# A change to a kernel

A Trainium2 kernel in raw Bass. Each change is traced through the code before it is run; then its result is given, and at the end why.

## The inputs

From the reference program:

~~~python
D_MODEL = 1024
BATCH = 1
SEQ = 128
DEPTH = 2
DEC_BATCH = 1
DEC_SEQ = 512
PAST_LEN = 128
GRID_W = 64
N_ATT_LAYERS = (DEPTH + 1) // 2
N_SSD_LAYERS = DEPTH // 2
EPS = 1e-6
MIX_W = D_MODEL
DA_HEADS = 4
DA_HD = 64
DA_QK_W = DA_HEADS * 2 * DA_HD
DA_V_W = DA_HEADS * 2 * DA_HD
POOL_W = MIX_W - DA_V_W
POOL_WINDOWS = (2, 4, 8, 16)
POOL_GROUPS = 4
POOL_GC = POOL_W // POOL_GROUPS
ATT_IN_W = 2 * DA_QK_W + DA_V_W + POOL_W
Q_BLOCK = 128
ROPE_THETA = 10000.0
ROPE_NF = DA_HD // 4
SSD_DI = 2 * D_MODEL
SSD_HEADDIM = 64
SSD_HEADS = SSD_DI // SSD_HEADDIM
SSD_GROUPS = 4
SSD_STATE = 128
SSD_CONV = 3
SSD_CHUNK = 128
SSD_XBC_W = SSD_DI + 2 * SSD_GROUPS * SSD_STATE
SSD_IN_W = SSD_DI + SSD_XBC_W + 2 * SSD_HEADS
D_FF = 2816
FFN_CONV = 3
kernel_name = "hybrid_diffusion_diffattn_pool_ssd_step"
~~~

The reference program's inputs, by name, type and shape:

~~~text
x_prompt: float32 [1, 128, 1024]
x_sample: float32 [1, 512, 1024]
cache_k: float32 [1, 1, 128, 4, 2, 64]
cache_v: float32 [1, 1, 128, 4, 128]
state_ssm_fwd: float32 [1, 1, 32, 64, 128]
state_ssm_bwd: float32 [1, 1, 32, 64, 128]
c: float32 [1, 1024]
c_ctx: float32 [1024]
ada_w: float32 [2, 1024, 6144]
ada_b: float32 [2, 6144]
norm_mix_g: float32 [2, 1024]
norm_ffn_g: float32 [2, 1024]
att_w_in: float32 [1, 1024, 2048]
att_lambda: float32 [1, 4, 64]
att_subln_g: float32 [1, 128]
pool_w: float32 [1, 4, 128, 128]
pool_scale: float32 [1, 512]
att_w_out: float32 [1, 1024, 1024]
ssd_w_in: float32 [1, 1024, 5184]
ssd_conv_w: float32 [1, 3, 3072]
ssd_conv_b: float32 [1, 3072]
ssd_dt_bias: float32 [1, 2, 32]
ssd_a_log: float32 [1, 2, 32]
ssd_d: float32 [1, 32]
ssd_norm_g: float32 [1, 2048]
ssd_w_out: float32 [1, 2048, 1024]
ffn_w_up: float32 [2, 1024, 5632]
ffn_conv_w: float32 [2, 3, 5632]
ffn_conv_b: float32 [2, 5632]
ffn_w_down: float32 [2, 2816, 1024]
final_norm_g: float32 [1024]
~~~

## The kernel

This version passes the check below. Parts that the changes do not touch are left out, as marked.

~~~python
import math
from contextlib import ExitStack
import numpy as np
import concourse.bass as bass
from concourse import mybir
F32 = mybir.dt.float32
F32R = mybir.dt.float32r
ALU = mybir.AluOpType
ACT = mybir.ActivationFunctionType
AXX = mybir.AxisListType.X
P = 128
D = 1024
KD = D // P
NP_, NS = 128, 512
W = NP_ + 1 + NS + 1
# ... lines 16 to 18 left out
CHUNKS = 1 + NS // P
# ... lines 20 to 25 left out
DI = 2048
GROUPS = 4
GH = 8
EPS = 1e-6
# ... lines 30 to 33 left out
T_E = T_F0 + FFN_TILES
T_O = T_E + 40
T_F1 = T_O + 16
T_END = T_F1 + FFN_TILES
A_B, A_E, A_O = T_B, T_E, T_O
A_F1 = A_O + 8
END = 229344
def chunk_col(c):
    return 0 if c == 0 else S0 + (c - 1) * P
# ... lines 43 to 54 left out
    after = {}
    def put(t, q, *ev):
        after.setdefault((t, q), []).append(ev)
# ... lines 58 to 109 left out
def ssd_schedule():
    after = {}
    def put(e, q, *ev):
        after.setdefault((e, q), []).append(ev)
# ... lines 114 to 116 left out
    for g in range(GROUPS):
# ... lines 118 to 123 left out
        slots = [(b + 7 + i // 2, i % 2) for i in range(0, 40)]
        for i, c in enumerate((4, 3, 2, 0)):
            put(*slots[i], "csb", g, c)
        for c in range(CHUNKS):
            at = (3, 6, 10, 13, 16)[c]
            put(*slots[at], "cb", g, c)
            if c < 4:
                put(*slots[at], "csf", g, c)
            put(*slots[at + 2], "yd", g, c)
            if c:
                put(*slots[at + 3], "yo", g, c)
# ... lines 135 to 142 stand in the diff
            out.append(("mm", e, q))
            out += sorted(after.pop((e, q), []), key=lambda ev: ev[1])
# ... lines 145 to 153 left out
G_AT = {ev: i + 1 for i, ev in enumerate(ev for ev in ATT if ev[0] in ("rbO", "pool"))}
# ... lines 155 to 160 left out
class Steps:
    def __init__(self, eng, sem):
        self.eng, self.sem, self.n, self.off = eng, sem, 0, 0
    def __call__(self, instruction):
        instruction.then_inc(self.sem, 1)
        self.n += 1
    def wait(self):
        self.eng.wait_ge(self.sem, self.off + self.n)
# ... lines 169 to 176 left out
def build(nc, A, O):
    with ExitStack() as ctx:
        base = -(-nc.sbuf_base // 32) * 32
        top = [base]
        def at(name, shape, dt, offset):
            t = nc.alloc_sbuf_tensor_at(name, shape, dt, offset=offset)
            return t, offset + -(-4 * int(np.prod(shape[1:])) // 32) * 32
# ... lines 184 to 186 left out
        def phase(start, end=END):
# ... lines 188 to 201 left out
        ones = fixed("ones", [P, P])
# ... lines 203 to 207 left out
        small = fixed("small", [P, 64])
        dtb_bc = fixed("dtb_bc", [P, 64])
        a_bc = fixed("a_bc", [P, 64])
        d_bc = fixed("d_bc", [P, 32])
        h_at = top[0]
# ... lines 213 to 218 stand in the diff
        yg, _ = at("yg", [P, 2 * KD, W], F32, g_at)
        dt_T, _ = at("dt_T", [64, W], F32, g_at)
        y_lo, _ = at("y_lo", [P, 2 * KD, W], F32R, g_at)
        ada0 = [at(f"ada0_{i}", [P, KD, 2 * P], F32, g_at + i * KD * 2 * P * 4)[0] for i in range(5)]
        ada0_lo = [at(f"ada0_lo{i}", [P, KD, 2 * P], F32R, g_at + i * KD * 2 * P * 4)[0] for i in range(5)]
# ... lines 224 to 228 left out
        ada1 = [fixed("ada1_0", [P, KD, 2 * P]), at("ada1_1", [P, KD, 2 * P], F32, END - 3 * ada_size)[0]]
        ada1_lo = [at(f"ada1_lo{i}", [P, KD, 2 * P], F32R, (ada_at, END - 3 * ada_size)[i])[0] for i in range(2)]
        ada_hi = [at(f"ada_hi{i}", [P, KD, 2 * P], F32R, END - (2 - i) * ada_size)[0] for i in range(2)]
        x_at = top[0]
        xT = fixed("xT", [P, KD, W])
        rest_at = top[0]
        a = phase(rest_at)
        sq = [a(f"sq{i}", [P, W]) for i in range(2)]
        diag = a("diag", [P, CHUNKS, P])
        tn = [a(f"tn{i}", [P, W]) for i in range(2)]
# ... lines 239 to 244 stand in the diff
        a("_pad_d", [P, CHUNKS, P])
        for _i in range(2):
# ... lines 247 to 278 left out
        bT = [a(f"bT{i}", [P, W]) for i in range(2)]
# ... lines 280 to 287 stand in the diff
        st_b = a("st_b", [P, 4, 512])
# ... lines 289 to 309 left out
        def bank(b, n=512, o=0):
            return ps[:, 512 * b + o:512 * b + o + n]
        def sem(name):
            return ctx.enter_context(nc.semaphore(name))
        raw_in = [sem(f"raw_in{i}") for i in range(4)]
        ada0_in = [sem(f"ada0_in{i}") for i in range(5)]
        ada1_in = [sem("ada1_in0"), sem("ada1_in1")]
        consts_in, par_dma, x_dma, bcast_in, wdt_in, ones_done = (sem(n) for n in
                                                       ("consts_in", "par_dma", "x_dma", "bcast_in", "wdt_in", "ones_done"))
        x_spilled, x_back, rope_in, ck_dma, cv_dma0, cv_dma1 = (sem(n) for n in (
            "x_spilled", "x_back", "rope_in", "ck_dma", "cv_dma0", "cv_dma1"))
        inv_in = sem("inv_in")
        k_stored, v_stored, acs_stored, st_in_dma, st_stored, fg_in = (sem(n) for n in (
            "k_stored", "v_stored", "acs_stored", "st_in_dma", "st_stored", "fg_in"))
        R_in, R_used = [sem("R_in0"), sem("R_in1")], sem("R_used")
        w_hi_done, w_split, mm_done = sem("w_hi_done"), sem("w_split"), sem("mm_done")
        acc_free_dve, acc_free_act = sem("acc_free_dve"), sem("acc_free_act")
        dve_step, act_step = sem("dve_step"), sem("act_step")
        par_ps, par_done, svec_done, memset_done, xt_ps, xt_done, wdt_hi_done, lam_e = (sem(n) for n in (
            "par_ps", "par_done", "svec_done", "memset_done", "xt_ps", "xt_done", "wdt_hi_done", "lam_e"))
# ... lines 330 to 335 stand in the diff
        qkv_raw, q_roped, k_roped, v_done, smax, pexp, att_a = (sem(n) for n in (
            "qkv_raw", "q_roped", "k_roped", "v_done", "smax", "pexp", "att_a"))
        aT_done, o_copied, o_sqd, o_ms, o_root, o_dg, o_n, o_hi, pool_in, pool_y, pool_hi, g_ready = (sem(n) for n in (
            "aT_done", "o_copied", "o_sqd", "o_ms", "o_root", "o_dg", "o_n", "o_hi", "pool_in", "pool_y", "pool_hi",
            "mix_ready"))
        ffn_id, ffn_silu, hm_done, ffn_hi, f_ready = (sem(n) for n in ("ffn_id", "ffn_silu", "hm_done", "ffn_hi",
                                                                       "ffn_ready"))
        dtT_mm, dtT_copied, dt_xb, dt_exp, da_done, acs_mm, acs_done, tot_w, acs_exp, wst_done, acsT_ps, acsT_done = (
            sem(n) for n in ("dtT_mm", "dtT_copied", "dt_xb", "dt_exp", "da_done", "acs_mm", "acs_done", "tot_w", "acs_exp",
                             "wst_done", "acsT_ps", "acsT_done"))
        ssd_mm, ssd_free_act, ssd_free_dve = sem("ssd_mm"), sem("ssd_free_act"), sem("ssd_free_dve")
        conv_id, conv_silu, zs_done, tok_done, xw_done, st_done, seg_done, seg_exp, cbm_done, W_done, y_done = (
            sem(n) for n in ("conv_id", "conv_silu", "zs_done", "tok_done", "xw_done", "st_done", "seg_done",
                             "seg_exp", "cbm_done", "W_done", "y_done"))
        st_copied, yg_done = sem("st_copied"), sem("yg_done")
        yn_hi, y_ready, y_sqd, y_ss, yr_ms, yr_root, yr_dg, yr_rb, yr_done = (sem(n) for n in (
            "yn_hi", "y_ready", "y_sqd", "y_ss", "yr_ms", "yr_root", "yr_dg", "yr_rb", "yr_done"))
        fin_ps, fin_y, so_x, da_read, pmat_in = sem("fin_ps"), sem("fin_y"), sem("so_x"), sem("da_read"), sem("pmat_in")
        y_stored = [sem("y_stored0"), sem("y_stored1")]
        block = ctx.enter_context(nc.Block())
        def pcol(name, i=0):
            return par[:, PARAM_AT[name] + i:PARAM_AT[name] + i + 1]
# ... lines 358 to 363 stand in the diff
        acc_ends, count = [], {"act": 0, "dve": 0}
# ... lines 365 to 369 left out
            acc_ends.append((who, count[who]))
# ... lines 371 to 376 stand in the diff
        def ssd_end(key):
# ... lines 378 to 385 left out
        def ssd_col(e):
            kind, m = ssd_tile(e)
            return m * P if kind == "z" else DI + m * P
# ... lines 389 to 399 left out
        def ada_bufs(s, half=None):
# ... lines 401 to 404 left out
        def ada_landed(s, half=None):
# ... lines 406 to 410 left out
        def _(sp):
# ... lines 412 to 468 left out
            sp.dma_start(wdt[:, :, :], w_ssd[:, :, DI + 3072:DI + 3072 + 64]).then_inc(wdt_in, 16)
# ... lines 470 to 474 left out
            sp.dma_start(scr_x, xT[:, :, :]).then_inc(x_spilled, 16)
# ... lines 476 to 511 left out
            sp.dma_start(xT[:, :, :], scr_x).then_inc(x_back, 16)
# ... lines 513 to 580 left out
            for e in range(40):
                load(e % 4, T_E + e, w_ssd[:, :, ssd_col(e):ssd_col(e) + P])
                if e == 3:
                    sp.wait_ge(acc_free_dve, dve_accs(A_E - 1))
                    sp.dma_start(scr_x, xT[:, :, :]).then_inc(x_spilled, 16)
# ... lines 586 to 602 left out
            sp.dma_start(xT[:, :, :], scr_x).then_inc(x_back, 16)
# ... lines 604 to 619 left out
        def _(pool):
            nc.gpsimd.memset(ones[:, :], 1.0).then_inc(ones_done, 1)
# ... lines 622 to 643 left out
        def _(pe):
            mm, tr = nc.tensor.matmul, nc.tensor.transpose
# ... lines 646 to 662 left out
            def ada_step(s, half=None):
                _, hi, lo, _ = ada_bufs(s, half)
# ... lines 665 to 667 left out
                for k in range(KD):
                    if k:
                        mm(bank(6, 2 * P)[0:2, :], svec4[:, k, 0:2], lo[:, k, :], start=False, stop=False)
                    ins = mm(bank(6, 2 * P)[0:4, :], svec4[:, k, :], hi[:, k, :], start=k == 0, stop=k == KD - 1)
                    if not k:
                        mm(bank(6, 2 * P)[0:2, :], svec4[:, k, 0:2], lo[:, k, :], start=False, stop=False)
                ins.then_inc(ada_mm, 1)
            def ada_turn(s, half=None, b=5):
                row = ada_bufs(s, half)[3]
                pe.wait_ge(ada_rows, s + 1)
                if not (isinstance(s, int) and s == 0):
                    pe.wait_ge(mod_done, s)
# ... lines 680 to 691 stand in the diff
                return mm(bank(pair + 1), ones[:, :], src[:, 1:CHUNKS, :], start=True, stop=True)
            def norm_rb(n):
# ... lines 694 to 704 left out
            for k in range(KD):
                if k >= 2:
                    pe.wait_ge(xt_done, k - 1)
                b = 4 if k % 2 == 0 else 2
                for c in range(CHUNKS):
# ... lines 710 to 718 stand in the diff
            ada_turn(7, b=0)
            norm_rb(0)
# ... lines 721 to 726 left out
            for ev in ATT:
                kind = ev[0]
                if kind == "mm":
                    _, t, q = ev
# ... lines 731 to 738 left out
                if kind == "S":
                    _, h, j = ev
# ... lines 741 to 772 left out
                elif kind == "T":
                    _, h, j = ev
# ... lines 775 to 779 left out
                elif kind == "PV":
                    _, h, j = ev
# ... lines 782 to 800 left out
                elif kind == "pool":
# ... lines 802 to 804 left out
                    for half, cols in enumerate(HALVES):
                        ins = mm(bank(b, HALF, 512 - HALF) if half == 0 else bank(b + 1, W - HALF), pmat[:, g, :],
                                 pooled[:, cols], start=True, stop=True)
                ins.then_inc(att_mm, 1)
            def out_tile(m, slot, t, n, ready=None):
                begin(t, m + A_B if isinstance(m, int) else None)
# ... lines 811 to 813 left out
            for m in range(8):
                out_tile(m, m % 2, T_B + m, 1, mix_wait if m == 0 else None)
                for s in ADA_B[m]:
# ... lines 817 to 826 stand in the diff
                for p, (m0, n) in enumerate(PARTS):
                    tp, ap = t0 + 2 * m0 + 8 * p, a0 + 2 * m0 + 8 * p
                    s0 = ADA_F + 16 * p
                    def pair(i, peeled, ada):
                        for half in range(2):
                            t = tp + 2 * i + half
                            pe.wait_ge(w_split, t + 1)
                            pe.wait_ge(acc_free_dve, dve_accs(ap) + 2 * i + half - 2)
                            steps(t, half, half, h_hi, h_lo, range(KD),
                                  ready=h_wait(n_) if peeled and p == 0 and half == 0 else None
# ... lines 837 to 852 left out
                    td, ad = tp + 2 * n, ap + 2 * n
                    def down(i, peeled):
                        for half in range(2):
                            t = td + 2 * i + half
                            pe.wait_ge(w_split, t + 1)
# ... lines 858 to 878 stand in the diff
                pe.wait_ge(y_ready, k + 1)
                part = k // KD
                for half in range(2):
                    if k % KD == 0:
                        pe.wait_ge(w_split, T_O + 2 * part + half + 1)
                    if k == 0:
                        pe.wait_ge(*acc_free(A_O + half - 2))
                    ins = steps(None, half, half, y_hi, y_lo, (k % KD,), k_of=lambda _: k, first=part == 0,
# ... lines 887 to 896 stand in the diff
                    who, n = SSD_END[u - 4]
                    pe.wait_ge(ssd_free_act if who == "act" else ssd_free_dve, n)
                return 4 + u % 4
            for ev in SSD:
                kind = ev[0]
                if kind == "mm":
                    _, e, q = ev
# ... lines 904 to 928 left out
                if kind == "sum":
                    pe.wait_ge(da_done, 1)
                    b = ssd_begin(ev + (0,))
                    for c in range(CHUNKS):
                        for d_, m_ in enumerate((m_le, m_ge)):
                            ins = mm(bank(b, 32, 64 * c + 32 * d_), m_, da3[:, c, 32 * d_:32 * d_ + 32], start=True,
# ... lines 935 to 937 left out
                    mm(bank(b, 320), ones[:, :], da, start=True, stop=True).then_inc(ssd_mm, 1)
                    continue
                if kind == "acsT":
                    pe.wait_ge(acs_done, 1)
                    for i in range(2):
                        b = ssd_begin(ev + (i,))
                        for c in (range(4) if i == 0 else (4,)):
                            ins = tr(bank(b, P, P * (c % 4))[0:64, :], acs[:, c, :], ident)
# ... lines 946 to 952 stand in the diff
                    for i in range(2):
                        b = ssd_begin(ev + (i,))
                        for c in (range(1, CHUNKS) if i == 0 else (0,)):
                            ins = tr(bank(b, P, (c - 1) * P if i == 0 else 0),
                                     bT[g % 2][:, chunk_col(c):chunk_col(c) + P], ident)
# ... lines 958 to 994 left out
                elif kind == "yo":
# ... lines 996 to 999 left out
                    for d_ in range(2):
                        b = ssd_begin(ev + (d_,))
                        src = st_f[c % 2][:, :] if d_ == 0 else st_b[:, c - 1, :]
                        mm(bank(b), cT[g % 2][:, cols], src, start=True, stop=True).then_inc(ssd_mm, 1)
# ... lines 1004 to 1019 left out
            def so_pair(i):
                for part in range(2):
                    for half in range(2):
                        pe.wait_ge(w_split, 4 * i + (T_O + 2 * part + half + 1))
                        if part == 0:
# ... lines 1025 to 1039 stand in the diff
                if c >= 2:
                    pe.wait_ge(fin_y, c - 1)
                b = 4 if c % 2 == 0 else 2
                for k in range(KD):
                    ins = tr(bank(b + k // 4, P, (k % 4) * P), xT[:, k, chunk_col(c):chunk_col(c) + P], ident)
                ins.then_inc(fin_ps, 1)
        @block.scalar
        def _(act):
# ... lines 1048 to 1051 left out
            for s_, name in enumerate(("c_ctx", "c")):
# ... lines 1053 to 1056 left out
            def ada_high(s, half=None):
                raw_, hi, _, _ = ada_bufs(s, half)
                act.wait_ge(*ada_landed(s, half))
                if not (isinstance(s, int) and s < 2):
# ... lines 1061 to 1065 left out
            for k in range(KD):
                act.wait_ge(xt_ps, k + 1)
                b = 4 if k % 2 == 0 else 2
# ... lines 1069 to 1077 stand in the diff
                l, j = n // 2, 3 * (n % 2)
                for k in range(KD):
                    act.wait_ge(t_done, 8 * n + k + 1)
                    for s_, cols in enumerate((slice(0, NP_), slice(S0, S0 + NS))):
# ... lines 1082 to 1091 left out
            A_(small[:, 18:20], small[:, 16:18], ACT.Exp).then_inc(lam_e, 1)
# ... lines 1093 to 1095 left out
            for ev in ATT:
                kind = ev[0]
                if kind == "mm":
                    _, t, q = ev
# ... lines 1100 to 1125 left out
                elif kind == "S":
                    _, h, j = ev
                    n = 5 * h + j
                    for c in range(2):
# ... lines 1130 to 1135 left out
                        A_(prob[j % 2][:, c, 0:P if j == 0 else KEYS], src, ACT.Exp, bias=small[:, i:i + 1],
                           scale=SCALE, accum_out=small[:, i + 4:i + 5]).then_inc(att_free_act, 1)
                elif kind == "T":
                    _, h, j = ev
# ... lines 1140 to 1142 left out
                elif kind == "PV":
                    _, h, j = ev
# ... lines 1145 to 1149 left out
                    if j == 4:
                        act.wait_ge(*att_end(ev))
                        A_(o_sq[:, 0:NP_], o_sb[:, 0:NP_], ACT.Square)
                        A_(o_sq[:, S0:S0 + NS], o_sb[:, S0:S0 + NS], ACT.Square).then_inc(o_sqd, 1)
                elif kind == "ssO":
                    act.wait_ge(*att_end(ev))
                    A_(small[:, 40:45], small[:, 32:37], ACT.Sqrt).then_inc(o_root, 1)
# ... lines 1157 to 1160 left out
                elif kind == "pool":
                    g = ev[1]
                    act.wait_ge(*att_end(ev))
# ... lines 1164 to 1178 stand in the diff
            def ffn(l, t0, a0):
                wc, bcol = PARAM_AT["ffn_conv_w"] + l * 132, PARAM_AT["ffn_conv_b"] + l * 44
                n_ = 2 * l + 1
                for p, (m0, n) in enumerate(PARTS):
                    tp, ap = t0 + 2 * m0 + 8 * p, a0 + 2 * m0 + 8 * p
                    f0 = FT * l + m0
                    def pair(i, ada):
                        for half, buf in enumerate((cg, cv)):
# ... lines 1187 to 1199 left out
                        act.wait_ge(acc_free_dve, 2 * i + dve_accs(ap))
                        A_(sg[:, :], cg[:, :], ACT.Silu).then_inc(ffn_silu, 1)
                        act.wait_ge(hm_done, i + (f0 + 1))
                        dst = g_hi[:, i, :] if isinstance(i, int) else g_hi[:, bass.ds(i, 1), :]
# ... lines 1204 to 1209 left out
                                pair(i, lo_ < n_ada)
                    if p == 2:
# ... lines 1212 to 1218 stand in the diff
            ffn(0, T_F0, T_F0)
            norm(2)
# ... lines 1221 to 1228 left out
            def y_high(k):
                if k == 0:
# ... lines 1231 to 1239 stand in the diff
            for ev in SSD:
                kind = ev[0]
                if kind == "mm":
                    _, e, q = ev
# ... lines 1244 to 1248 left out
                    if what == "z":
                        A_(yg[:, m, :], acc(e % 2), ACT.Silu).then_inc(acc_free_act, 1)
# ... lines 1251 to 1257 left out
                    buf = conv_buf(e)
                    A_(buf[:, :], acc(e % 2), ACT.Identity, bias=conv_row("ssd_conv_b", m),
                       scale=conv_row("ssd_conv_w", 24 + m)).then_inc(conv_id, 1)
                    act.wait_ge(acc_free_dve, dve_accs(A_E + e))
# ... lines 1262 to 1268 stand in the diff
                    step(A_(dt_e, dt_x, ACT.Abs))
                    step.wait()
# ... lines 1271 to 1317 left out
            act.wait_ge(yr_ms, 1)
# ... lines 1319 to 1325 stand in the diff
            norm(3)
            ffn(1, T_F1, A_F1)
            act.wait_ge(ms_done, 5)
            A_(small[:, 8:13], small[:, 0:5], ACT.Sqrt).then_inc(root_done, 1)
        @block.vector
        def _(dve):
            tt, ts, stt, cp = nc.vector.tensor_tensor, nc.vector.tensor_scalar, nc.vector.scalar_tensor_tensor, \
# ... lines 1333 to 1336 left out
            step(nc.vector.memset(xT[:, :, NP_:S0], 0.0))
            step(nc.vector.memset(xT[:, :, W - 1:W], 0.0))
            def h_zeros():
                for t_ in (h_hi, h_lo):
                    step(nc.vector.memset(t_[:, :, NP_:S0].bitcast(F32), 0.0))
                    step(nc.vector.memset(t_[:, :, W - 1:W].bitcast(F32), 0.0))
                step.wait()
            h_zeros()
            nc.vector.memset(small[:, 63:64], 0.0).then_inc(memset_done, 1)
            dve.wait_ge(par_ps, 1)
            step(cp(par[:, 0:512], bank(4)))
            step.wait()
            cp(par[:, 512:N_PARAM], bank(5, N_PARAM - 512)).then_inc(par_done, 1)
            def ada_low(s, half=None):
                raw_, hi, lo, _ = ada_bufs(s, half)
# ... lines 1352 to 1356 left out
            def mod_evac(s, b=5):
                dve.wait_ge(ada_cols, s + 1)
                if isinstance(s, int):
# ... lines 1360 to 1362 left out
                tt(dst, bank(b, 4).rearrange("p (a b) -> p a b", b=2), bc(bias, 2, 2), ALU.add).then_inc(mod_done, 1)
            def gains(n, after):
# ... lines 1365 to 1367 left out
                g0 = PARAM_AT[name] + 8 * l
# ... lines 1369 to 1379 stand in the diff
                dve.wait_ge(rb_done, n + 1)
                l, j = n // 2, 3 * (n % 2)
                def low(k):
                    dve.wait_ge(h_hi_done, 8 * n + k + 1)
                    for s_, cols in RANGES:
                        ins = stt(h_lo[:, k, cols], tn[k % 2][:, cols], modc(l, j, k, s_), f32(h_hi[:, k, cols]),
                                  ALU.add, ALU.subtract)
                        (step(ins) if s_ == 0 else ins.then_inc(h_ready, 1))
                for k in range(KD):
                    if k >= 2:
                        dve.wait_ge(h_ready, 8 * n + k - 1)
                    for s_, cols in RANGES:
                        rbp = bank(4, P) if s_ == 0 else bank(5)
                        ins = stt(tn[k % 2][:, cols], xT[:, k, cols], gain1[:, n, k, s_:s_ + 1], rbp, ALU.mult,
# ... lines 1394 to 1398 left out
            dve.wait_ge(svec_done, 2)
# ... lines 1400 to 1405 stand in the diff
            step(tt(lam_in[:, 2, :], lam_in[:, 2, :], lam_in[:, 3, :], ALU.mult))
            step.wait()
            step(nc.vector.tensor_reduce(small[:, 16:17], lam_in[:, 0, :], AXX, ALU.add))
            nc.vector.tensor_reduce(small[:, 17:18], lam_in[:, 2, :], AXX, ALU.add).then_inc(lam_s, 1)
# ... lines 1410 to 1441 left out
            for ev in ATT:
                kind = ev[0]
                if kind == "mm":
                    _, t, q = ev
                    if q != 3:
                        continue
                    if t >= 12:
# ... lines 1449 to 1454 left out
                        cp(pb[0][:, 152:152 + NS], src[:, S0:S0 + NS]).then_inc(acc_free_dve, 1)
                        dve.wait_ge(acc_free_dve, dve_accs(t))
# ... lines 1457 to 1477 left out
                if kind in ("rotq", "rotk"):
# ... lines 1479 to 1487 left out
                    if kind == "rotq":
# ... lines 1489 to 1494 left out
                        nc.vector.memset(small[:, 62:63], 0.0).then_inc(q_roped, 1)
                    else:
# ... lines 1497 to 1501 left out
                        nc.vector.memset(small[:, 61:62], 0.0).then_inc(k_roped, 1)
                elif kind == "S":
                    _, h, j = ev
# ... lines 1505 to 1512 left out
                elif kind == "T":
                    _, h, j = ev
# ... lines 1515 to 1524 left out
                    stt(att[j % 2][:, 0:n], prob[j % 2][:, 1, 0:n], small[:, 58:59], att[j % 2][:, 0:n], ALU.mult,
                        ALU.add).then_inc(att_a, 1)
                    dve.wait_ge(att_a, 5 * h + j + 1)
                    t_before[j % 2] = ATT_USE[ev]
                elif kind == "ssO":
                    h = ev[1]
                    b = att_wait(ev)
                    ts(small[:, 32:37], bank(b, 5), 1.0 / P, EPS, ALU.mult, ALU.add).then_inc(att_free_dve, 1)
# ... lines 1533 to 1561 left out
            def residual(l, j, m, slot):
                for s_, cols in RANGES:
                    if isinstance(m, int):
                        x_, gate = xT[:, m, cols], modc(l, j, m, s_)
                    else:
                        x_ = xT[:, bass.ds(m, 1), cols]
                        gate = mod[:, bass.ds(m + (l * 48 + j * 8), 1), s_:s_ + 1]
                    ins = stt(x_, acc(slot)[:, cols], gate, x_, ALU.mult, ALU.add)
                    (step(ins) if s_ == 0 else ins.then_inc(acc_free_dve, 1))
            dve.wait_ge(x_back, 16)
            for m in range(8):
# ... lines 1573 to 1576 left out
                    if s > 8:
                        mod_evac(s - 1)
# ... lines 1579 to 1585 stand in the diff
                wc = PARAM_AT["ffn_conv_w"] + l * 132
                n_ = 2 * l + 1
                for p, (m0, n) in enumerate(PARTS):
# ... lines 1589 to 1591 left out
                    def pcol_at(r):
                        return par[:, r:r + 1] if isinstance(r, int) else par[:, bass.ds(r, 1)]
                    def pair(i, ada):
                        for half, buf in enumerate((cg, cv)):
# ... lines 1596 to 1602 left out
                            stt(buf[:, 0:W - 1], src[:, 1:W], pcol_at(m + (wc + 88)), buf[:, 0:W - 1], ALU.mult,
                                ALU.add).then_inc(acc_free_dve, 1)
# ... lines 1605 to 1611 left out
                        dve.wait_ge(acc_free_dve, 2 * i + (dve_accs(ap) + 1))
# ... lines 1613 to 1625 left out
                    td = tp + 2 * n
                    def down(i):
# ... lines 1628 to 1638 stand in the diff
            step.wait()
            norm(2)
# ... lines 1641 to 1645 left out
            def series(powers):
                for k in powers:
                    chain(tt(dt_p, dt_p, dt_z, ALU.mult))
                    chain(ts(dt_p, dt_p, 1.0 / k, None, ALU.add))
            def time_steps(e):
# ... lines 1651 to 1659 left out
                elif e == 2:
                    series((5, 3, 1))
                    chain(stt(dt_p, dt_p, 2.0, dt_s, ALU.mult, ALU.mult))
                    chain(stt(dt[:, :, :], c64(dt_x), 0.0, c64(dt_p), ALU.max, ALU.add))
# ... lines 1664 to 1670 left out
            def y_low(k):
                dve.wait_ge(yn_hi, k + 1)
# ... lines 1673 to 1678 stand in the diff
                if i >= 2:
                    dve.wait_ge(ssd_mm, SSD_USE[CS_LIST[i - 2]] + 1)
                tt(h64(xw[i % 2][:, :]), h64(x_tok[g % 2][:, c, :]), per_head(wst, c, 0 if kind == "csf" else 1, g),
                   ALU.mult).then_inc(xw_done, 1)
            n_id = 0
            for ev in SSD:
                kind = ev[0]
                if kind == "mm":
                    _, e, q = ev
# ... lines 1688 to 1691 left out
                    buf = bT[g % 2] if i == 0 else cT[g % 2] if i == 1 else cx
# ... lines 1693 to 1697 left out
                    stt(buf[:, 0:W - 1], src[:, 1:W], par[:, row + 48:row + 49], buf[:, 0:W - 1], ALU.mult, ALU.add
                        ).then_inc(acc_free_dve, 1)
# ... lines 1700 to 1702 left out
                if kind == "dtT":
                    b = ssd_wait(ev)
                    tt(c64(dt_x), c64(bank(b, 320)), bc(dtb_bc[:, :], 1, CHUNKS), ALU.add).then_inc(ssd_free_dve, 1)
                    dve.wait_ge(*ssd_end(ev))
                    nc.vector.memset(small[:, 60:61], 0.0).then_inc(dt_xb, 1)
                    time_steps(0)
                    continue
                if kind == "sum":
# ... lines 1711 to 1716 left out
                    nc.vector.memset(small[:, 60:61], 0.0).then_inc(acs_done, 1)
                    continue
                if kind == "acsT":
                    dve.wait_ge(acs_exp, 1)
# ... lines 1721 to 1728 stand in the diff
                xt = x_tok[g % 2][:, c, :]
# ... lines 1730 to 1732 left out
                elif kind in ("csb", "csf"):
# ... lines 1734 to 1741 left out
                    if c == 0:
# ... lines 1743 to 1746 left out
                        nc.vector.memset(small[:, 60:61], 0.0).then_inc(st_done, 1)
                    else:
# ... lines 1749 to 1751 left out
                        tt(new, st_tmp[:, :], bank(b), ALU.add).then_inc(ssd_free_dve, 1)
                        dve.wait_ge(*ssd_end(ev))
                        nc.vector.memset(small[:, 60:61], 0.0).then_inc(st_done, 1)
# ... lines 1755 to 1771 left out
                elif kind == "yd":
# ... lines 1773 to 1780 left out
                    tt(y_, y_, bank(b), ALU.add).then_inc(ssd_free_dve, 1)
                    dve.wait_ge(*ssd_end(ev))
                    if c == 0:
                        nc.vector.memset(small[:, 60:61], 0.0).then_inc(y_done, 1)
                elif kind == "yo":
                    y_ = y1[c % 2][:, :]
                    for d_ in range(2):
# ... lines 1788 to 1790 left out
                        ins = tt(y_, y_, y2[:, :], ALU.add)
# ... lines 1792 to 1796 left out
                elif kind == "yT":
# ... lines 1798 to 1800 left out
                    dst = yg[:, 4 * g:4 * g + 4, chunk_col(c):chunk_col(c) + P]
# ... lines 1802 to 1809 stand in the diff
            dve.wait_ge(yr_rb, 1)
# ... lines 1811 to 1814 left out
            def so_residual(i):
                for half in range(2):
                    m = 2 * i + half
                    dve.wait_ge(mm_done, 4 * i + (T_O + 2 + half + 1))
                    buf = tn[half]
                    for s_, cols in RANGES:
                        gate = modc(1, 2, m, s_) if isinstance(m, int) else \
                            mod[:, bass.ds(m + (48 + 16), 1), s_:s_ + 1]
                        ins = stt(buf[:, cols], acc(half)[:, cols], gate, rbs[:, cols], ALU.mult, ALU.mult)
                        (step(ins) if s_ == 0 else ins.then_inc(acc_free_dve, 1))
                    dve.wait_ge(acc_free_dve, 2 * i + (dve_accs(A_O) + half))
                    for s_, cols in RANGES:
# ... lines 1827 to 1838 stand in the diff
            inv_root(4)
            dve.wait_ge(fg_in, 16)
            for c in range(CHUNKS):
# ... lines 1842 to 1845 left out
                stt(y_out[c % 2][:, :], src, small[:, 48 + c:49 + c], fg_bc[:, :], ALU.mult, ALU.mult
# ... lines 1847 to 1872 left out
        for at, n in ((0, NP_), (NP_, NS)):
# ... lines 1874 to 1892 left out
~~~

## The check

Each version is built for the chip and then run in the instruction-level simulator with its race detector on. The run must end, and the outputs must be finite and agree with the reference within bounds. A version can fail by a data race, a semaphore race, a deadlock, NaN or inf, wrong values, a read of memory that it has not written, or a refusal by the build. The simulator fills memory that was never written with NaN and refuses most reads of bytes that still belong to an earlier tile. The race detector takes semaphore waits and drains, with what follows from them, as order. Queue order serves between TensorE's matmuls and transposes, except in the row-tile case below; on another engine it does not order a compute instruction's write after an earlier compute instruction's read, whatever the distance. It also counts as data races, when nothing orders them, two engines on one PSUM bank and 32-partition quadrant, reads included; two matmuls from different row tiles of one tiling mode into one bank and quadrant; and two Pool instructions in which different Q7 cores both read or both write the same 16 partitions, the cores being counted from each operand's start partition. A wait on an engine's compute instruction covers its earlier compute instructions. Most reads of SBUF or PSUM bytes last written under another tensor's name are refused, padding included.

## Change 1, to the kernel above

~~~diff
--- before.py
+++ after.py
@@ -135,8 +135,11 @@
             put(*slots[at + 5], "yT", g, c)
         put(*slots[10], "stT", g)
         if g == GROUPS - 1:
-            for k in range(12):
-                put(*slots[7 + k], "yn", g, k)
+            for i, ks in ((6, (0, 1)), (10, (2, 3, 4)), (13, (5, 6, 7)), (16, (8, 9, 10, 11))):
+                for k in ks:
+                    put(*slots[i], "ynorm", g, k)
+            for k, i in enumerate((8, 9, 11, 12, 13, 14, 15, 16, 17, 18, 19, 20)):
+                put(*slots[i], "yout", g, k)
     out = []
     for e in range(40):
         for q in range(2):
@@ -213,6 +216,7 @@
         h_hi = fixed("h_hi", [P, KD, W], F32R)
         h_lo = fixed("h_lo", [P, KD, W], F32R)
         y_hi, _ = at("y_hi", [P, 2 * KD, W], F32R, h_at)
+        sums0, _ = at("sums0", [P, W], F32, (h_at + (2 * KD - 1) * W * 4) // 32 * 32)
         g_at = top[0]
         g_hi = fixed("g_hi", [P, KD, W], F32R)
         g_lo = fixed("g_lo", [P, KD, W], F32R)
@@ -239,6 +243,7 @@
         cg, cv, sg, hm = (a(n, [P, W]) for n in ("cg", "cv", "sg", "hm"))
         rbs = a("rbs", [P, W])
         ada_row = [a(f"ada_row{i}", [P, 2 * P]) for i in range(2)]
+        sums_ = a("sums", [P, W])
         a = phase(rest_at, END - 2 * ada_size)
         for _i in range(2):
             a(f"_pad{_i}", [P, W])
@@ -280,8 +285,9 @@
         cT = [a(f"cT{i}", [P, W]) for i in range(2)]
         b_tok = [a(f"b_tok{i}", [P, CHUNKS, P]) for i in range(2)]
         x_tok = [a(f"x_tok{i}", [P, CHUNKS, 512]) for i in range(2)]
-        y_sq = (bT[0], cT[0])
         cx = a("cx", [P, W])
+        y_sums, y_sq = bT[0], (cT[0], x_tok[0][:, :, :].rearrange("p c n -> p (c n)")[:, 0:W])
+        y_sq_end = (cT[0], bT[1])
         R = a("R", [P, 2, GH, P])
         xdt = a("xdt", [P, 2, 512])
         xw = [a(f"xw{i}", [P, 512]) for i in range(2)]
@@ -330,6 +336,7 @@
         abc_done, lam_s = sem("abc_done"), sem("lam_s")
         ada_hi_done, ada_split, ada_mm, ada_rows, ada_cols, mod_done = (sem(n) for n in (
             "ada_hi_done", "ada_split", "ada_mm", "ada_rows", "ada_cols", "mod_done"))
+        sq_added, y_added = sem("sq_added"), sem("y_added")
         sq_ready, ss_done, ms_done, root_done, diag_done, rb_done, t_done, h_hi_done, h_ready = (sem(n) for n in (
             "sq_ready", "ss_done", "ms_done", "root_done", "diag_done", "rb_done", "t_done", "h_hi_done", "h_ready"))
         att_mm, att_free_act, att_free_dve = sem("att_mm"), sem("att_free_act"), sem("att_free_dve")
@@ -358,6 +365,8 @@
         def modc(layer, j, k, s):
             i = layer * 48 + j * 8 + k
             return mod[:, i, s:s + 1]
+        def sums(n):
+            return sums0[:, :] if n == 0 else sums_[:, :]
         def acc_free(a_):
             ends = acc_ends[a_]
             return (acc_free_act if ends[0] == "act" else acc_free_dve), ends[1]
@@ -371,6 +380,8 @@
         def dve_accs(a_):
             assert acc_ends[a_][0] == "dve"
             return acc_ends[a_][1]
+        def y_squares(k):
+            return y_sums[:, :] if k == 0 else (y_sq if k < 12 else y_sq_end)[k % 2][:, 0:W]
         def att_end(key):
             who, n = ATT_END[ATT_USE[key]]
             return (att_free_act if who == "act" else att_free_dve), n
@@ -680,12 +691,11 @@
                 for j in range(2):
                     ins = mm(bank(b, 2, 2 * j), row[0:4, j * P:(j + 1) * P], pick[0:4, 0:2], start=True, stop=True)
                 ins.then_inc(ada_cols, 1)
-            def ss(n, m, buf):
-                pe.wait_ge(sq_ready, 8 * n + m + 1)
+            def ss(n):
+                pe.wait_ge(sq_added, 7 * n + 7)
                 for c in range(CHUNKS):
-                    ins = mm(bank(7, 1, c), buf[:, chunk_col(c):chunk_col(c) + P], ones[:, 0:1],
-                             start=isinstance(m, int) and m == 0 and c == 0,
-                             stop=isinstance(m, int) and m == 7 and c == CHUNKS - 1, skip_group_check=True)
+                    ins = mm(bank(7, 1, c), sums(n)[:, chunk_col(c):chunk_col(c) + P], ones[:, 0:1], start=True,
+                             stop=True)
                 ins.then_inc(ss_done, 1)
             def rb(src, pair=4):
                 mm(bank(pair, P), ones[:, :], src[:, 0, :], start=True, stop=True)
@@ -710,9 +720,7 @@
                     ins = tr(bank(b, P) if c == 0 else bank(b + 1, P, (c - 1) * P), x_in[:, c, k * P:(k + 1) * P],
                              ident)
                 ins.then_inc(xt_ps, 1)
-                if k >= 1:
-                    ss(0, k - 1, sq[(k - 1) % 2])
-            ss(0, 7, sq[1])
+            ss(0)
             for s in range(1, 8):
                 ada_step(s)
                 ada_turn(s - 1, b=0)
@@ -817,10 +825,8 @@
                     ada_step(s)
                     if s > 8:
                         ada_turn(s - 1)
-                if m:
-                    ss(1, m - 1, sq[(m - 1) % 2])
             ada_turn(19)
-            ss(1, 7, sq[1])
+            ss(1)
             norm_rb(1)
             def ffn(l, t0, a0):
                 n_ = 2 * l + 1
@@ -858,21 +864,10 @@
                             pe.wait_ge(acc_free_dve, dve_accs(ad) + 2 * i + half - 2)
                             ready = (lambda k: pe.wait_ge(f_ready, FT * l + m0 + k + 1)) if peeled and half == 0 else None
                             steps(t, half, half, g_hi, g_lo, range(n), n=n, ready=ready).then_inc(mm_done, 1)
-                            if p == 2 and not (peeled and half == 0):
-                                ss(n_ + 1, 2 * i + half - 1, sq[(half + 1) % 2]) if peeled else \
-                                    ss_later(n_ + 1, 2 * i + half - 1, sq[(half + 1) % 2])
                     down(0, True)
                     with pe.Fori(1, 4) as i:
                         down(i, False)
-                ss_end(n_ + 1, 7, sq[1])
-            def ss_later(n, m, buf, end=False):
-                pe.wait_ge(sq_ready, m + (8 * n + 1))
-                for c in range(CHUNKS):
-                    ins = mm(bank(7, 1, c), buf[:, chunk_col(c):chunk_col(c) + P], ones[:, 0:1], start=False,
-                             stop=end and c == CHUNKS - 1, skip_group_check=True)
-                ins.then_inc(ss_done, 1)
-            def ss_end(n, m, buf):
-                ss_later(n, m, buf, True)
+                ss(n_ + 1)
             ffn(0, T_F0, T_F0)
             norm_rb(2)
             def y_part(k):
@@ -887,10 +882,6 @@
                                 last=part == 1)
                     if k % KD == KD - 1:
                         ins.then_inc(mm_done, 1)
-                for c in range(CHUNKS):
-                    ins = mm(bank(1, 1, 400 + c), y_sq[k % 2][:, chunk_col(c):chunk_col(c) + P], ones[:, 0:1],
-                             start=False, stop=k == 15 and c == 4, skip_group_check=True)
-                ins.then_inc(y_ss, 1)
             def ssd_begin(key):
                 u = SSD_USE[key]
                 if u >= 4:
@@ -946,7 +937,7 @@
                         ins.then_inc(ssd_mm, 1)
                     continue
                 g = ev[1]
-                if kind == "yn":
+                if kind == "yout":
                     y_part(ev[2])
                 elif kind == "trB":
                     pe.wait_ge(conv_silu, 6 * g + 1)
@@ -1025,15 +1016,16 @@
                             pe.wait_ge(acc_free_dve, 2 * i + (half + dve_accs(A_O) - 2))
                         steps(None, half, half, y_hi, y_lo, range(KD), k_of=lambda k: 8 * part + k, first=part == 0,
                               last=part == 1).then_inc(mm_done, 1)
-                        if part == 0:
-                            ss_later(3, 2 * i + (half - 2), sq[half])
             for k in range(12, 16):
                 y_part(k)
+            pe.wait_ge(y_added, 15)
+            for c in range(CHUNKS):
+                ins = mm(bank(6, 1, c), y_sums[:, chunk_col(c):chunk_col(c) + P], ones[:, 0:1], start=True, stop=True)
+            ins.then_inc(y_ss, 1)
             y_rb()
             with pe.Fori(1, 4) as i:
                 so_pair(i)
-            ss_later(3, 6, sq[0])
-            ss_end(3, 7, sq[1])
+            ss(3)
             norm_rb(3)
             ffn(1, T_F1, A_F1)
             for c in range(CHUNKS):
@@ -1069,9 +1061,9 @@
                 A_(xT[:, k, 0:NP_], bank(b, P), ACT.Copy)
                 A_(xT[:, k, S0:S0 + NS], bank(b + 1), ACT.Copy).then_inc(xt_done, 1)
                 act.wait_ge(xt_done, k + 1)
-                if k >= 2:
-                    act.wait_ge(ss_done, k - 1)
-                A_(sq[k % 2][:, :], xT[:, k, :], ACT.Square).then_inc(sq_ready, 1)
+                if k >= 3:
+                    act.wait_ge(sq_added, k - 2)
+                A_(sq[k % 2][:, :] if k else sums(0), xT[:, k, :], ACT.Square).then_inc(sq_ready, 1)
             def norm(n):
                 act.wait_ge(ms_done, n + 1)
                 A_(small[:, 8:13], small[:, 0:5], ACT.Sqrt).then_inc(root_done, 1)
@@ -1164,15 +1156,19 @@
                     A_(g_hi[:, 4 + g, :], pmul[:, :], ACT.Copy).then_inc(pool_hi, 1)
             def square(n, m, free, buf):
                 act.wait_ge(*free)
-                act.wait_ge(ss_done, m + (8 * n - 1))
-                A_(buf[:, :], xT_at(m), ACT.Square).then_inc(sq_ready, 1)
+                if isinstance(m, int) and m == 0:
+                    act.wait_ge(ss_done, n)
+                    buf = sums(n)
+                else:
+                    act.wait_ge(sq_added, 7 * n if isinstance(m, int) and m < 2 else m + (7 * n - 2))
+                A_(buf, xT_at(m), ACT.Square).then_inc(sq_ready, 1)
             def xT_at(m):
                 return xT[:, m, :] if isinstance(m, int) else xT[:, bass.ds(m, 1), :]
             act.wait_ge(x_back, 16)
             for m in range(8):
                 for s in ADA_B[m]:
                     ada_high(s)
-                square(1, m, (acc_free_dve, dve_accs(A_B + m)), sq[m % 2])
+                square(1, m, (acc_free_dve, dve_accs(A_B + m)), sq[m % 2][:, :])
             norm(1)
             def taps_of(name, row):
                 return par[:, bass.ds(row, 1)] if not isinstance(row, int) else par[:, row:row + 1]
@@ -1212,7 +1208,7 @@
                         ad = ap + 2 * n
                         def down(i):
                             for half in range(2):
-                                square(n_ + 1, 2 * i + half, (acc_free_dve, 2 * i + (dve_accs(ad) + half)), sq[half])
+                                square(n_ + 1, 2 * i + half, (acc_free_dve, 2 * i + (dve_accs(ad) + half)), sq[half][:, :])
                         down(0)
                         with act.Fori(1, 4) as i:
                             down(i)
@@ -1231,9 +1227,9 @@
                     act.wait_ge(mm_done, T_E + 40)
                 act.wait_ge(*ssd_end(("yT", k // 4, 4)))
                 A_(y_hi[:, k, :], yg[:, k, :], ACT.Copy, scale=pcol("ssd_norm_g", k)).then_inc(yn_hi, 1)
-                if k >= 2:
-                    act.wait_ge(y_ss, k - 1)
-                A_(y_sq[k % 2][:, :], yg[:, k, :], ACT.Square).then_inc(y_sqd, 1)
+                if k >= 3:
+                    act.wait_ge(y_added, k - 2)
+                A_(y_squares(k), yg[:, k, :], ACT.Square).then_inc(y_sqd, 1)
             def conv_buf(e):
                 g, i = divmod(e, 10)
                 return bT[g % 2] if i == 0 else cT[g % 2] if i == 1 else cx
@@ -1262,7 +1258,7 @@
                     A_(buf[:, :], buf[:, :], ACT.Silu).then_inc(conv_silu, 1)
                     continue
                 g = ev[1]
-                if kind == "yn":
+                if kind == "ynorm":
                     y_high(ev[2])
                 elif kind == "dtT":
                     act.wait_ge(dt_xb, 1)
@@ -1319,7 +1315,7 @@
             A_(small[:, 8:13], small[:, 0:5], ACT.Sqrt).then_inc(yr_root, 1)
             def so_squares(i):
                 for half in range(2):
-                    square(3, 2 * i + half, (so_x, 2 * i + (half + 1)), sq[half])
+                    square(3, 2 * i + half, (so_x, 2 * i + (half + 1)), sq[half][:, :])
             so_squares(0)
             with act.Fori(1, 4) as i:
                 so_squares(i)
@@ -1369,11 +1365,16 @@
                 step(stt(gain1[:, n, :, :], mod[:, l * 48 + j * 8:l * 48 + j * 8 + 8, :], 1.0,
                          bc(par[:, g0:g0 + 8], 2, 2), ALU.add, ALU.mult))
             def inv_root(n):
-                dve.wait_ge(ss_done, 8 * n + 8)
+                dve.wait_ge(ss_done, n + 1)
                 ts(small[:, 0:5], bank(7, 5), 1.0 / D, EPS, ALU.mult, ALU.add).then_inc(ms_done, 1)
                 dve.wait_ge(root_done, n + 1)
                 step(nc.vector.reciprocal(small[:, 48:53], small[:, 8:13]))
                 step.wait()
+            def add_square(n, m, buf):
+                dve.wait_ge(sq_ready, m + (8 * n + 1))
+                if not (isinstance(m, int) and m == 1):
+                    dve.wait_ge(sq_added, m + (7 * n - 1))
+                tt(sums(n), sums(n), buf[:, :], ALU.add).then_inc(sq_added, 1)
             def norm(n):
                 inv_root(n)
                 tt(diag[:, :, :], bc(ident, 1, CHUNKS), bc(small[:, 48:53], 2, P), ALU.mult).then_inc(diag_done, 1)
@@ -1400,6 +1401,8 @@
             step(tt(svec4[:, :, 2:4], svec[:, :, :], f32(svec4[:, :, 0:2]), ALU.subtract))
             ada_low(0)
             ada_row_out(0)
+            for k in range(1, KD):
+                add_square(0, k, sq[k % 2])
             ada_low(1)
             dve.wait_ge(bcast_in, 64)
             step(tt(lam_in[:, 0, :], lam_in[:, 0, :], lam_in[:, 1, :], ALU.mult))
@@ -1579,7 +1582,10 @@
                 dve.wait_ge(mod_done, ADA_B[m][-1])
                 dve.wait_ge(mm_done, T_B + m + 1)
                 residual(0, 2, m, m % 2)
+                if m >= 2:
+                    add_square(1, m - 1, sq[(m - 1) % 2])
             mod_evac(19)
+            add_square(1, 7, sq[1])
             gains(1, 20)
             norm(1)
             def ffn(l, t0, a0):
@@ -1628,11 +1634,14 @@
                         for half in range(2):
                             dve.wait_ge(mm_done, 2 * i + (td + half + 1))
                             residual(l, 5, 2 * i + half, half)
+                            if p == 2 and not isinstance(i, int):
+                                add_square(n_ + 1, 2 * i + (half - 1), sq[1 - half])
                     down(0)
                     with dve.Fori(1, 4) as i:
                         step.turn(i - 1, 2)
                         down(i)
                     step.leave(3)
+                add_square(n_ + 1, 7, sq[1])
             ffn(0, T_F0, T_F0)
             gains(2, 48)
             gains(3, 48)
@@ -1673,6 +1682,10 @@
                 dve.wait_ge(y_sqd, k + 1)
                 stt(y_lo[:, k, :], yg[:, k, :], pcol("ssd_norm_g", k), f32(y_hi[:, k, :]), ALU.mult, ALU.subtract
                     ).then_inc(y_ready, 1)
+                if k:
+                    if k > 1:
+                        dve.wait_ge(y_added, k - 1)
+                    tt(y_sums[:, :], y_sums[:, :], y_squares(k), ALU.add).then_inc(y_added, 1)
             def weigh(ev):
                 kind, g, c = ev
                 i = CS_AT[ev]
@@ -1721,8 +1734,9 @@
                     tt(wst[:, :, :], wst[:, :, :], dt[:, :, :], ALU.mult).then_inc(da_read, 1)
                     dve.wait_ge(da_read, 1)
                     continue
-                if kind == "yn":
+                if kind == "ynorm":
                     y_low(ev[2])
+                if kind in ("ynorm", "yout"):
                     continue
                 g = ev[1]
                 c = ev[2] if len(ev) > 2 else 0
@@ -1802,8 +1816,8 @@
                     tt(dst, bank(b).rearrange("p (q n) -> p q n", q=4), dst, ALU.mult).then_inc(ssd_free_dve, 1)
             for k in range(12, 16):
                 y_low(k)
-            dve.wait_ge(y_ss, 16)
-            ts(small[:, 0:5], bank(1, 5, 400), 1.0 / DI, EPS, ALU.mult, ALU.add).then_inc(yr_ms, 1)
+            dve.wait_ge(y_ss, 1)
+            ts(small[:, 0:5], bank(6, 5), 1.0 / DI, EPS, ALU.mult, ALU.add).then_inc(yr_ms, 1)
             dve.wait_ge(yr_root, 1)
             chain(nc.vector.reciprocal(small[:, 48:53], small[:, 8:13]))
             tt(diag[:, :, :], bc(ident, 1, CHUNKS), bc(small[:, 48:53], 2, P), ALU.mult).then_inc(yr_dg, 1)
@@ -1827,12 +1841,15 @@
                         x_ = xT[:, m, cols] if isinstance(m, int) else xT[:, bass.ds(m, 1), cols]
                         ins = tt(x_, x_, buf[:, cols], ALU.add)
                         (step(ins) if s_ == 0 else ins.then_inc(so_x, 1))
+                    if not isinstance(i, int):
+                        add_square(3, 2 * i + (half - 1), sq[1 - half])
             so_residual(0)
             with dve.Fori(1, 4) as i:
                 step.turn(i - 1, 4)
                 dve.wait_ge(so_x, 2 * i)
                 so_residual(i)
             step.leave(3)
+            add_square(3, 7, sq[1])
             h_zeros()
             norm(3)
             ffn(1, T_F1, A_F1)
~~~

### Trace

1. Hunks, in order.
- Schedule: "yn" splits into "ynorm" (ACT/DVE) and "yout" (PE), in new slots of group 3.
- `sums0`: [P, W] F32 at `(h_at + 15*W*4)//32*32`, over the h/y_hi region.
- `sums_`: one new W buffer in the first phase.
- `y_sums`, `y_sq`, `y_sq_end`: reuse bT[0], cT[0], x_tok[0], bT[1].
- Semaphores `sq_added`, `y_added`; helpers `sums`, `y_squares`.
- PE: `ss(n)` becomes five matmuls after all adds; per-tile `ss` calls and `ss_later`/`ss_end` go.
- PE: `y_part` loses its bank 1 sums; five matmuls into bank 6 replace them.
- ACT: norm 0 squares, `square` and `y_high` wait on the add semaphores.
- DVE: `add_square` added in norm 0, the out tiles, the ffn down loops and the so loop; `y_low` adds; waits `ss_done` n+1 and `y_ss` 1.

2. Counts of the norm protocol. Each norm gives 8 `sq_ready`, 7 `sq_added`, 1 `ss_done`. PE waits `sq_added` 7n+7, and DVE then waits `ss_done` n+1. For n=0: k=1 fills sq[1], k=2 fills sq[0], k=3 waits `sq_added` 1, which is the read of sq[1], and k=7 waits 5, the read of square 5. For n=2: m=0 waits `ss_done` 2; m=1 waits 14; m=2 waits 14; m=3 waits 15, the add of square 1; m=7 waits 19. In `add_square`, m=1 waits `sq_ready` 8n+2, which covers the write of `sums(n)` by m=0. Each later m waits 7n+m-1, its predecessor. The counts agree.

3. Can the down loop deadlock? DVE trip i=0 makes residuals 0 and 1 with no add. Trip 1: residual 2, add 1 (sq[1]); residual 3, add 2 (sq[0]). Square 3 needs residual 3 and add 1, both ahead of add 2 on DVE. Trip 3 ends with add 6, and the trailing call does m=7 from sq[1]. The so loop has the same order through `so_x`. For the out tiles, m=2 does add 1 and m=7 does add 6, then add 7 follows `mod_evac(19)`. No cycle appears here.

4. Norm 0 order: DVE adds after `ada_row_out(0)`. ACT stalls at k=3 until the first add, and PE stalls behind `xt_done`. This closes if PE issues `ada_step(0)` before the transposes; that call is in left-out lines, but the later loop starts at `range(1, 8)`, so it precedes `ss(0)` somewhere. Its exact position is not printed.

5. Who else owns the bytes of `sums0`? W = 128+1+512+1 = 642, so a row is 2568 bytes. h_hi takes 8*2568 = 20544 bytes, a multiple of 32, so h_lo spans offsets 20544 to 41088 from h_at. `sums0` starts at 15*2568 = 38520, rounded down to 38496, and ends at 41064. Inside h_lo that is 17952 to 20520. Row k=7 of h_lo starts at 17976. So `sums0` covers the last six columns of k=6 (636 to 641) and columns 0 to 635 of k=7.

6. Are any of these bytes expected to survive norm 0? At the start DVE runs `h_zeros()`, with `t_[:, :, NP_:S0]` (column 128) and `t_[:, :, W - 1:W]` (column 641) for h_hi and h_lo. Two of those zeroed cells lie under `sums0`: h_lo[:, 6, 641] is `sums0` element 5, and h_lo[:, 7, 128] is element 134.
The next line increments `memset_done`. ACT's squares read `xT[:, k, :]`, including xT's zeroed pads, so the same DVE sequence precedes them. The ACT wait on it is left out.
Then k=0 does `A_(... sums(0), xT[:, k, :], ACT.Square)`, and seven DVE adds rewrite all 642 elements. Both zeros are lost.

7. Does norm 0 restore them? DVE `low(k)` writes `h_lo[:, k, cols]` for `s_, cols in RANGES`; the partner ranges are `bank(4, P)` for 128 columns and `bank(5)` for 512. ACT's matching loop spells them out: `slice(0, NP_), slice(S0, S0 + NS)`. With S0 = 129 these are columns 0 to 127 and 129 to 640. Columns 128 and 641 are never written. h_lo[:, 6, 636:641] and the data columns of k=7 are rewritten, so only the two pad cells stay. They hold sums of squares, written under the name `sums0`.

8. Is there another `h_zeros()` in time? The printed calls are at the start and just before `norm(3)`, the second being needed because y_hi overwrites the region. A range before the attention loop is left out on DVE; the passing code had no printed alias of h there to require a third call, and the diff adds none.

9. Are the pad cells read? The matmuls take W in two halves: the printed pool matmul writes `bank(b, HALF, 512 - HALF)` and `bank(b + 1, W - HALF)` for `HALVES`. Accumulators are consumed across all W: `A_(buf[:, :], acc(e % 2), ...)` and `src[:, 1:W]` in the convolutions. `steps(t, half, half, h_hi, h_lo, range(KD), ...)` therefore streams h_lo's pad columns, which is why they are zeroed at all. The body of `steps` is left out. The attention projections are the likely first such read, and `ffn(0)` comes later with the same operand. By the check's rule, bytes last written as `sums0` and read as h_lo are refused, padding included. Were the read allowed, column 641 and column 128 would feed nonzero values into the convolutions at the sequence edges.

10. y path. `y_squares`: k=0 goes to bT[0]; odd k below 12 go to x_tok[0], even k to cT[0]; k=13 and 15 go to bT[1]. Group 3 works with index 1, so index 0 belongs to group 2, whose last "yo" slot is slots[19] at b+16, against group 3's slots[6] ten tiles on at b+20. k=12 to 15 run after the event loop, and `y_high` waits on `("yT", 3, 4)`. k=3 waits `y_added` 1, and PE waits 15, then increments `y_ss` once. Bank 6 is an ssd bank: DVE reached `y_added` 15 after its last bank reads, so the write is behind them. ACT's reads precede `y_sqd` in its queue. These close.

11. PSUM sums. `ss` now writes five single columns of bank 7 with start=True each. The Trainium skill's PSUM page says a first matmul clears bits over the bank and not data, so the finished columns keep their values. fp32 operands, one-column outputs and SBUF DVE adds are legal forms. The growth of 2568 bytes for `sums_` cannot be totalled from the printed lines; its overlap with other phases is likewise unprinted.

12. Weighing. The semaphore counts and the y path hold. The fault is `sums0` laid over two zeroed pad cells of h_lo that norm 0 does not rewrite. It happens on every schedule and is met at the first full-width matmul on h_lo, long before outputs are compared, so wrong values come second. The remaining doubt is in the left-out lines, chiefly a possible re-zeroing there. The forecast is a refused read of another tensor's bytes.

Verdict before the run: it reads memory that it has not written, or goes out of bounds (chance of passing: 10 in 100).

### Result

The version read memory that it had not written, or went out of bounds.

~~~text
RuntimeError: Attempt to read data for sbuf tensor h_lo_64 (id: 21) accessed memory that's potentially conflicting with
  - sums0_66 (line 185, 
~~~

## Why change 1 failed

Another version passed the same check. Against the failing version:

~~~diff
--- before.py
+++ after.py
@@ -1337,7 +1337,6 @@
                     step(nc.vector.memset(t_[:, :, NP_:S0].bitcast(F32), 0.0))
                     step(nc.vector.memset(t_[:, :, W - 1:W].bitcast(F32), 0.0))
                 step.wait()
-            h_zeros()
             nc.vector.memset(small[:, 63:64], 0.0).then_inc(memset_done, 1)
             dve.wait_ge(par_ps, 1)
             step(cp(par[:, 0:512], bank(4)))
@@ -1377,6 +1376,8 @@
                 tt(sums(n), sums(n), buf[:, :], ALU.add).then_inc(sq_added, 1)
             def norm(n):
                 inv_root(n)
+                if n in (0, 3):
+                    h_zeros()
                 tt(diag[:, :, :], bc(ident, 1, CHUNKS), bc(small[:, 48:53], 2, P), ALU.mult).then_inc(diag_done, 1)
                 dve.wait_ge(rb_done, n + 1)
                 l, j = n // 2, 3 * (n % 2)
@@ -1850,7 +1851,6 @@
                 so_residual(i)
             step.leave(3)
             add_square(3, 7, sq[1])
-            h_zeros()
             norm(3)
             ffn(1, T_F1, A_F1)
             inv_root(4)
~~~

The change lays `sums0` over the h region. A row is 642*4 = 2568 bytes, so `sums0` runs from offset 38496 to 41064 from `h_at`, which is 17952 to 20520 inside `h_lo`. It covers columns 636 to 641 of k=6 and 0 to 635 of k=7, including the pad cells `h_lo[:, 6, 641]` and `h_lo[:, 7, 128]`.

The early `h_zeros()` zeroes those cells. ACT's first square and seven DVE adds then write all of `sums0`. `low(k)` writes only `RANGES`, so both cells stay under the other name. A full-width `h_lo` read, likely a matmul in `steps`, is refused. The message names both tensors but not the instruction. The deciding rule comes from the check's text: most reads of bytes last written under another name are refused, padding included.

In the kernel before the change the same early `h_zeros()` was safe because no printed buffer was laid over h between it and norm 0.

The repair drops the early call and zeroes inside `norm` after `inv_root(n)`, whose `ss_done` wait covers PE's reads of `sums0`. That is a cure.

A chip would be harmed too: the pads would hold sums of squares, no later norm rewrites them before the first ffn, and its `src[:, 1:W]` taps carry pad columns into columns 127 and 640 (not run).

The trace in hindsight. The forecast was right. Steps 5 to 7 decided it: the byte overlap, the two lost zeros and the ranges that do not restore them. Recounting gives the same 17952 to 20520, elements 5 and 134, and the add counts of steps 2, 3 and 10. No step that the forecast rests on is false. Step 11 gives the growth for `sums_` as 2568 bytes, which is the bare row: the printed `at` rounds such a row up to 2592, so if `phase` allocates through it the growth is 2592. Steps 4, 6, 8 and 9 rested partly on left-out lines: the place of `ada_step(0)`, the ACT wait, a possible third zeroing, and the body of `steps`. The result settles two of these: no unseen line re-zeroed the cells in time, and they are read under `h_lo`. The instruction that reads first remains unnamed. The space left open in step 11 was no obstacle, since the build reached the simulator.

To carry over. When a new buffer is laid over an existing one, map its bytes to the old tensor's rows and check the pad cells under it that are zeroed once: each must be zeroed or reloaded with its zero, under its own name, after the new buffer's last use and before the next full-width read.
